# A change to a kernel

A Trainium2 kernel in Tile. Each change is traced through the code before it is run; then its result is given, and at the end why.

## The inputs

From the reference program:

~~~python
D_MODEL = 1024
BATCH = 1
SEQ = 256
DEPTH = 2
GRID_W = 64
CTX_LEN = 256
N_MIXERS = 3
D_FF = 4 * D_MODEL
DEEPNORM_ALPHA = (2 * DEPTH) ** 0.25
DEEPNORM_BETA = (8 * DEPTH) ** -0.25
LN_EPS = 1e-5
RMS_EPS = 1e-6
GLA_HEADS = 4
GLA_DK = D_MODEL // 2
GLA_DV = D_MODEL
GLA_HK = GLA_DK // GLA_HEADS
GLA_HV = GLA_DV // GLA_HEADS
GLA_RANK = 16
GLA_GATE_NORM = 16.0
GLA_CHUNK = 64
GLA_IN = 2 * GLA_DK + 2 * GLA_DV + 2 * GLA_RANK
SSD_DI = 2 * D_MODEL
SSD_HEADDIM = 64
SSD_HEADS = SSD_DI // SSD_HEADDIM
SSD_GROUPS = 8
SSD_REP = SSD_HEADS // SSD_GROUPS
SSD_STATE = 128
SSD_CONV = 5
SSD_CHUNK = 64
SSD_GN = SSD_GROUPS * SSD_STATE
SSD_CONV_DIM = SSD_DI + 2 * SSD_GN
SSD_IN = SSD_DI + SSD_CONV_DIM + 2 * SSD_HEADS
HY_ORDER = 2
HY_SHORT = 3
HY_EMB = 33
HY_FW = 64
HY_DECAY_TARGET = 1e-2
HY_FAST_DECAY = 0.3
HY_SLOW_DECAY = 1.5
HY_FILTER_GAIN = 0.05
HEAD_DIM = 64
ROPE_BASE = 10000.0
EPS = 1e-6
NEG_INF = -1e30
Q_BLOCK = 128
NA_HEADS = 8
NA_WIN_R = 8
NA_WIN_C = 16
def setup_inputs(seed=0):
    out = dict(first_inputs(seed))
    for name, value in second_inputs(seed + 1).items():
        if name != "x":
            out[name + "_2"] = value
    return out
def setup_inputs(seed=0):
    import zlib
    import numpy as np
    out = dict(_drawn_inputs(seed))
    spreads = {}
    factors = {'gla_b_a2': 5.122,
     'gla_norm': 8.0,
     'ssd_conv_b': 8.0,
     'ssd_d': 8.0,
     'ssd_norm': 8.0,
     'na_rpb_2': 8.0,
     'na_q_g_2': 8.0,
     'na_k_g_2': 8.0,
     'mla_cq_g_2': 8.0,
     'mla_ckv_g_2': 6.794,
     'mla_q_g_2': 8.0,
     'mla_k_g_2': 8.0,
     'diff_q_g_2': 8.0,
     'diff_k_g_2': 8.0,
     'diff_lk1_2': 5.045,
     'diff_lq2_2': 8.0,
     'diff_lk2_2': 3.063,
     'diff_subln_g_2': 3.768}
    for name, (base, spread) in spreads.items():
        noise = np.random.default_rng([zlib.crc32(name.encode()), seed]).standard_normal(out[name].shape)
        drawn = base * np.exp(spread * noise) if base else spread * noise
        out[name] = __import__('jax').numpy.asarray(drawn.astype(out[name].dtype))
    for name, factor in factors.items():
        out[name] = (out[name] * factor).astype(out[name].dtype)
    return out
~~~

## The kernel

This version passes the check below. Parts that the changes do not touch are left out, as marked.

~~~python
import math
from collections import deque
from contextlib import ExitStack, contextmanager
import numpy as np
import concourse.bass as bass
import concourse.tile as tile
from concourse import mybir
from concourse.masks import make_identity
F32 = mybir.dt.float32
F32R = mybir.dt.float32r
I32 = mybir.dt.int32
U8 = mybir.dt.uint8
# ... lines 13 to 15 left out
PSUM = bass.MemoryType.PSUM
P = 128
# ... lines 18 to 36 left out
GPK = (1,)
# ... lines 38 to 68 left out
D = 1024
# ... lines 70 to 74 left out
def _tile_w(w, chunks, ku=None):
    kdim = w.shape[0]
    kb = kdim // P
    ku0 = ku
    out, c0 = [], 0
    for wd in chunks:
        ku = ku0 or _ku(kb, wd)
        blk = w[:, c0:c0 + wd].reshape(kb // ku, ku, P, wd).transpose(0, 2, 1, 3)
        out.append(np.ascontiguousarray(blk).reshape(-1))
        c0 += wd
    assert c0 == w.shape[1], (c0, w.shape)
# ... lines 86 to 94 left out
def _gla_masks():
# ... lines 96 to 98 left out
    for c in GLA_LEVELS:
        B = (p // (2 * c)) * 2 * c + c
        f.append(np.where(p >= B, (t >= B) & (t <= p), (t > p) & (t <= B - 1)))
        b.append(np.where(p < B, (t >= p) & (t <= B - 1), (t >= B) & (t < p)))
    f.append(t <= p)
    b.append(t >= p)
# ... lines 105 to 109 left out
    for li, c in enumerate(GLA_LEVELS[2:]):
        same = (j // (2 * c)) == (i // (2 * c))
        jh = (j // c) % 2
        ih = (i // c) % 2
        lv[:, 0, li] = same & (jh == 0) & (ih == 1)
        lv[:, 1, li] = same & (jh == 1) & (ih == 0)
# ... lines 116 to 119 left out
OFF2 = {n: (1024 * sum(w for _, w in IN2[:i]), IN2[i][1]) for i, (n, _) in enumerate(IN2)}
# ... lines 121 to 129 left out
def host_block2(A, I):
# ... lines 131 to 141 left out
    for l in range(2):
# ... lines 143 to 145 left out
        A[f"win2{l}"] = _tile_w(I["w_in_2"][l], [w for _, w in IN2])
# ... lines 147 to 189 left out
    ap[:, 0:16] = a[:, 0:16]
    ap[:, 32:48] = a[:, 16:32]
    A["gwa"] = np.ascontiguousarray(ap.reshape(8, P, 64).transpose(1, 0, 2)).reshape(-1)
    a2 = np.zeros((64, 512), np.float32)
    for d in range(2):
        a2[32 * d:32 * d + 16] = I["gla_w_a2"][0, d]
        a2[32 * d + 16] = I["gla_b_a2"][0, d]
    A["gwa2"] = a2
    A["gnorm"] = np.ascontiguousarray(I["gla_norm"])
    A["gwout"] = _tile_w(I["gla_w_out"][0], [512] * 2)
    w = I["ssd_w_in"][0]
    z, xbc, dt = np.split(w, [2048, 6144], axis=1)
    perm = []
    for g in range(8):
        perm += [np.arange(g * 256, (g + 1) * 256), 2048 + np.arange(g * 128, (g + 1) * 128),
                 3072 + np.arange(g * 128, (g + 1) * 128)]
    perm = np.concatenate(perm)
    cols = [dt]
    for g in range(8):
        cols += [xbc[:, perm[g * 512:(g + 1) * 512]], z[:, g * 256:(g + 1) * 256]]
    A["swin"] = _tile_w(np.concatenate(cols, 1), [64] + [512, 256] * 8)
    cw = np.concatenate([I["ssd_conv_w"][0], I["ssd_conv_b"]], 0)[:, perm]
    A["scw"] = np.ascontiguousarray(cw.reshape(6, 32, P).transpose(2, 1, 0))
    A["sdtb"] = np.ascontiguousarray(I["ssd_dt_bias"].reshape(1, 64))
    A["salog"] = np.ascontiguousarray(I["ssd_a_log"].reshape(1, 64))
    A["sd"] = np.ascontiguousarray(I["ssd_d"])
    A["snorm"] = _col(I["ssd_norm"][0])
    A["swout"] = _tile_w(I["ssd_w_out"][0], [512] * 2)
    m, s, lv, bd = _gla_masks()
    A["gm_f"], A["gm_b"] = m[0], m[1]
    t = np.arange(P)
    A["tri"] = np.concatenate([s[0], s[1], t[:, None] <= t[None], t[:, None] >= t[None]], 1).astype(np.float32)
    A["gmlv"] = lv
    host_block2(A, I)
    A["gmbd"] = bd
    return A
class X:
    def __init__(self, mode):
        self.mode = mode
        self.h, self.l = [], []
class K:
    def __init__(self, tc, A, out, ctx, dbg=None):
        self.tc, self.nc, self.A, self.out, self.ctx = tc, tc.nc, A, out, ctx
        self.dbg = dbg or {}
# ... lines 234 to 239 stand in the diff
        self.n = 0
        nc = self.nc
        self.cst = ctx.enter_context(tc.tile_pool(name="cst", bufs=1))
        self.per = ctx.enter_context(tc.tile_pool(name="per", bufs=1))
        self.sb = None
        self.dr = ctx.enter_context(tc.tile_pool(name="dr", bufs=1, space=bass.MemoryType.DRAM))
        self.hs = [self.dr.tile([P, D], F32, name=f"hs{t}") for t in range(2)]
        self.psp = ctx.enter_context(tc.tile_pool(name="psp", bufs=1, space=PSUM))
        self.ident = self.cst.tile([P, P], F32, name="ident")
        make_identity(nc, self.ident)
        self.ones = self.cst.tile([P, P], F32, name="ones")
        nc.vector.memset(self.ones, 1.0)
        self.mhalf = self.cst.tile([P, 4], F32, name="mhalf")
        nc.vector.memset(self.mhalf, -0.5)
        self.sel = self.cst.tile([P, 8], F32, name="sel")
        nc.vector.memset(self.sel, 0.0)
        for g in range(4):
            nc.vector.tensor_copy(out=self.sel[32 * g:32 * g + 32, :], in_=self.ident[32 * g:32 * g + 32, 32 * g:32 * g + 8])
    @contextmanager
    def phase(self, name):
        old = self.sb
        with self.tc.tile_pool(name=name, bufs=1, reuse_waits="tile") as pool:
            self.sb = pool
            yield
        self.sb = old
    @contextmanager
    def prio(self, d):
        self.tc.cur_priority += d
        yield
        self.tc.cur_priority -= d
    def t(self, shape, tag, bufs=2, dt=F32):
        self.n += 1
        return self.sb.tile(list(shape), dt, name=f"{tag}_{self.n}", tag=tag, bufs=bufs)
    def tp(self, shape, tag, bufs=2, dt=F32):
        self.n += 1
        return self.per.tile(list(shape), dt, name=f"{tag}_{self.n}", tag=tag, bufs=bufs)
    def tx(self, shape, tag, dt):
        self.n += 1
        return self.xp.tile(list(shape), dt, name=f"{tag}_{self.n}", tag=tag, bufs=self.xbufs)
    def ta(self, shape, tag, bufs=2):
        self.n += 1
# ... lines 281 to 287 stand in the diff
    def rsqrt(self, v, n, tag="rsq"):
        nc = self.nc
        y = self.tp([P, 32], tag + "y", 2)[:, :n]
        if n <= POWN:
            nc.gpsimd.tensor_tensor(out=y, in0=v, in1=self.mhalf[:, :n], op=ALU.pow)
            return y
        w = self.tp([P, 32], tag + "w", 2)[:, :n]
        nc.vector.tensor_scalar(out=y.bitcast(I32), in0=v.bitcast(I32), scalar1=1, scalar2=None,
                                op0=ALU.logical_shift_right)
        nc.vector.tensor_scalar(out=y.bitcast(I32), in0=y.bitcast(I32), scalar1=-1, scalar2=0x5F3759DF,
                                op0=ALU.mult, op1=ALU.add)
        nc.vector.tensor_scalar(out=v, in0=v, scalar1=-0.5, scalar2=None, op0=ALU.mult)
        for _ in range(3):
            nc.vector.tensor_tensor(out=w, in0=y, in1=y, op=ALU.mult)
            nc.vector.tensor_tensor(out=w, in0=w, in1=v, op=ALU.mult)
            nc.vector.scalar_tensor_tensor(out=y, in0=w, scalar=1.5, in1=y, op0=ALU.add, op1=ALU.mult)
        return y
    def rows(self, ap1, n, tag, bufs=1):
        r = self.t([P, n], tag, bufs)
        self.nc.sync.dma_start(out=r, in_=ap1.partition_broadcast(P))
        return r
    def unit(self, w, off, ku, wd, mode):
        with self.prio(-self.wprio):
            return self._unit(w, off, ku, wd, mode)
    def _unit(self, w, off, ku, wd, mode):
        nc = self.nc
        n = ku * wd
        raw = self.tp([P, 1024], "wr", 3)
        nc.sync.dma_start(out=raw[:, :n], in_=w[off:off + P * n].rearrange("(p f) -> p f", p=P))
        if mode == "f4":
            return [(raw[:, i * wd:(i + 1) * wd],) for i in range(ku)]
        hi = self.tp([P, 1024], "wh", 2, F32R)
        lo = self.tp([P, 1024], "wl", 2, F32R)
        nc.scalar.copy(out=hi[:, :n], in_=raw[:, :n])
        eng = self.loeng
        if eng == "mix":
            self.nlo = getattr(self, "nlo", 0) + 1
            eng = LOMIX[self.nlo % len(LOMIX)]
        getattr(nc, eng).tensor_tensor(out=lo[:, :n], in0=raw[:, :n], in1=hi[:, :n].bitcast(F32), op=ALU.subtract)
        return [(hi[:, i * wd:(i + 1) * wd], lo[:, i * wd:(i + 1) * wd]) for i in range(ku)]
    def gemm(self, w, off, kb, wd, x, jobs):
        nc = self.nc
        banks, place = [], []
        ku = _ku(kb, wd)
        free = 0
        for kind, c0, nco, t0, nt, sink in jobs:
            nf = nt if kind == "F" else nco
            if free < nf:
                banks.append(dict(ps=self.ps("acc", 4), first=True, left=0))
                free = 512
            b = banks[-1]
            place.append((b, 512 - free, nf))
# ... lines 340 to 342 left out
        for g in range(ng):
# ... lines 344 to 346 left out
            for j0 in range(0, nj, step):
                for low in range(2):
                    for (kind, c0, nco, t0, nt, sink), (b, fo, nf) in zip(jobs[j0:j0 + step], place[j0:j0 + step]):
                        M = nco if kind == "F" else nt
                        o = b["ps"][:M, fo:fo + nf]
                        for i in range(ku):
                            k = g * ku + i
                            wv = parts[i][low][:, c0:c0 + nco]
                            for xp in (x.h[k],) if low else (x.h[k], x.l[k]):
# ... lines 356 to 359 left out
                                mm = nc.tensor.matmul(out=o, lhsT=wv if kind == "F" else xv, rhs=xv if kind == "F" else wv,
                                                      start=b["first"], stop=bool(fin and b["left"] == 0))
                                b["first"] = False
            self.anchor = mm.ins.name
            if self.rate:
                self.tick()
        for (kind, c0, nco, t0, nt, sink), (b, fo, nf) in zip(jobs, place):
# ... lines 367 to 369 left out
    def grow_x(self, x, nk, n):
        for _ in range(nk):
            x.h.append(self.tx([P, n], "xh", F32R if x.mode == "r3" else F32))
            if x.mode == "r3":
                x.l.append(self.tx([P, n], "xl", F32R))
# ... lines 375 to 377 left out
    def put_x(self, x, k, ps, affine=None, t0=0):
        nc = self.nc
        n = x.h[k].shape[1]
        if affine is None:
            h = x.h[k][:, t0:t0 + ps.shape[1]]
            nc.scalar.copy(out=h, in_=ps)
            if x.mode == "r3":
                nc.vector.tensor_tensor(out=x.l[k][:, t0:t0 + ps.shape[1]], in0=ps, in1=h.bitcast(F32), op=ALU.subtract)
            return
        if x.mode == "r3" and all(bi == 0.0 for *_, bi in affine):
            for c0, c1, sc, _ in affine:
                h = x.h[k][:, c0:c1]
                nc.scalar.mul(out=h, in_=ps[:, c0:c1], mul=sc)
                nc.vector.scalar_tensor_tensor(out=x.l[k][:, c0:c1], in0=ps[:, c0:c1], scalar=sc, in1=h.bitcast(F32),
# ... lines 392 to 394 left out
        for c0, c1, sc, bi in affine:
            nc.scalar.activation(out=f[:, c0:c1], in_=ps[:, c0:c1], func=AF.Identity, scale=sc, bias=bi)
# ... lines 397 to 399 left out
    def transposed(self, x, src, affine_of=None, k0=0):
        nc = self.nc
        nt = len(src)
        for i in range(src[0].shape[1] // P):
# ... lines 404 to 406 left out
            self.put_x(x, k0 + i, p[:, :nt * P], None if affine_of is None else affine_of(k0 + i))
# ... lines 408 to 414 left out
        nc.scalar.activation(out=th, in_=x, func=AF.Tanh, scale=0.5)
        nc.vector.scalar_tensor_tensor(out=th, in0=th, scalar=1.0, in1=x, op0=ALU.add, op1=ALU.mult)
        nc.vector.tensor_scalar(out=s[:, :, 6:8], in0=th, scalar1=0.5, scalar2=None, op0=ALU.mult)
        return s
    def ada_chunk(self, w, ch, s, bt, dst, plus, early, group):
        nc = self.nc
        off = ch * 1024 * 512
        b = bt[:, ch * 4:ch * 4 + 4]
        tag = ("ps", 3) if early else self.bgtag
        first, n = group["p"] is None, group["n"]
        i = len(group["dst"])
        group["dst"].append((dst, b, plus))
        for half in range(2):
            x = self.t([P, 2048], "wst", 7) if early else self.ta([P, 2048], "wrd", 1)
            for j in range(2):
                o = off + (2 * half + j) * P * 1024
                src = w[o:o + P * 1024].rearrange("(p f) -> p f", p=P)
                d = nc.sync.dma_start(out=x[:, j * 1024:(j + 1) * 1024], in_=src)
                if not early:
                    self.not_before(d)
            if group["p"] is None:
                group["p"] = self.ps(*tag)
            p = group["p"]
            mms = []
            for g in range(4):
                mms.append(nc.tensor.matmul(
                    out=p[32 * g:32 * g + 32, :], lhsT=s[:, half * 4 + g, 6 - 2 * i:38 - 2 * i],
                    rhs=x[:, g * 512:(g + 1) * 512], start=first and half == 0, stop=i == n - 1 and half == 1))
            self.tc.add_manual_dep(mms[0].ins, d.ins.name, mybir.DependencyInfo(
                mybir.DependencyClass.Sync, mybir.DependencyReason.DATA), reason="starts with the others")
        if i < n - 1:
            yield PEY
            return
        r = self.ta([P, 512], "adac", 2)
        nc.scalar.copy(out=r, in_=p)
        p = self.ps(*tag)
        for j in range(4):
            nc.tensor.matmul(out=p[:, 2 * n * j:2 * n * j + 2 * n], lhsT=r[:, j * P:(j + 1) * P], rhs=self.sel[:, :2 * n],
                             start=j == 0, stop=j == 3)
        for i, (dst, b, plus) in enumerate(group["dst"]):
            for si, d in dst:
                nc.vector.scalar_tensor_tensor(out=d, in0=p[:, 0:8 * n].rearrange("p (j s) -> p s j", j=4)[:, 2 * i + si, :],
                                               scalar=plus, in1=b, op0=ALU.add, op1=ALU.add)
        yield PEY
    def not_before(self, x):
# ... lines 460 to 472 stand in the diff
            dst = [(si, res[si][:, half * 4:half * 4 + 4]) for si in sets]
            self.bg.append(self.ada_chunk(w, 2 * m + half, s, bt, dst, plus, early, group or self.group(1)))
        return res
    def group(self, n):
        return dict(n=n, p=None, dst=[])
    def tick(self):
        self.owed = min(self.owed + self.rate, 8)
        while self.owed > 0 and self.bg:
            self.owed -= self.step()
    def step(self):
        n = next(self.bg[0], 0)
        if n == 0:
            self.bg.popleft()
        return n
    def finish(self, n):
        while len(self.bg) > n:
            self.step()
    def row_of(self, col, tag="row", bufs=4):
        return self.row_load(self.col_to_dram(col), tag, bufs)
    def row_load(self, d, tag="row", bufs=4, eng="sync"):
        r = self.t([P, D], tag, bufs)
        getattr(self.nc, eng).dma_start(out=r, in_=d.rearrange("k p -> (k p)").partition_broadcast(P))
        return r
    def col_to_dram(self, col, bank=("ps", 3)):
        nc = self.nc
        self.n += 1
        d = self.dr.tile([KD, P], F32, name=f"rowd{self.n}")
        p = self.ps(*bank)
        nc.tensor.transpose(p[:KD, :P], col, self.ident)
        t = self.tp([KD, P], "rowt", NRW)
        nc.scalar.copy(out=t, in_=p[:KD, :P])
        nc.sync.dma_start(out=d, in_=t)
        return d
    def row_halves(self, col):
        nc = self.nc
        d = self.col_to_dram(col)
        res = []
        for c in range(2):
            res.append(self.t([P, 512], "btg", NBTG))
            nc.sync.dma_start(out=res[c], in_=d[4 * c:4 * c + 4, :].rearrange("k p -> (k p)").partition_broadcast(P))
        return res
    def stats(self, r, t, half):
        if t not in self.st:
            self.st[t] = self.tp([P, 2, 6], "lnst", 4)
        self.nc.vector.bn_stats(out=self.st[t][:, half, :], in_=r[t][:, half * 512:(half + 1) * 512])
    def norm(self, r, ts, out=None):
# ... lines 519 to 521 left out
        for i, t in enumerate(ts):
# ... lines 523 to 528 left out
        for i, t in enumerate(ts):
            o = r[t] if out is None else out[i]
# ... lines 531 to 541 left out
    def fill_x(self, x, r, c0, cols):
        nc = self.nc
        sc, bi = cols
        for k in range(KD):
# ... lines 546 to 548 left out
            h = x.h[k][:, c0:c0 + 256]
# ... lines 550 to 555 left out
            if x.mode == "r3":
                nc.scalar.copy(out=h, in_=f)
                nc.vector.tensor_tensor(out=x.l[k][:, c0:c0 + 256], in0=f, in1=h.bitcast(F32), op=ALU.subtract)
    def gain(self, r, i, eng=None, after=False):
        eng = eng or getattr(self.nc, GAINENG)
        g, b = self.rows(self.A["lng"][i, :], D, "row", 4), self.rows(self.A["lnb"][i, :], D, "row", 4)
        for x in r:
            o = eng.tensor_tensor(out=x, in0=x, in1=g, op=ALU.mult)
            if after:
                self.not_before(o)
            eng.tensor_tensor(out=x, in0=x, in1=b, op=ALU.add)
    def mod_cols(self, sh, sc1, i):
        nc = self.nc
        if i is None:
# ... lines 570 to 577 left out
    def ffn(self, l, h, u, gates, mode, between=None, later=None):
# ... lines 579 to 581 left out
        acc = [self.t([P, D], "facc", nt) for _ in range(nt)]
# ... lines 583 to 585 left out
        for q in range(4):
# ... lines 587 to 589 left out
            for c in range(2):
                def sink(p, k, c0, hx=hx):
                    n = p.shape[1]
                    cs = slice(c0, c0 + n)
# ... lines 594 to 606 left out
                for c0, m0 in parts:
                    jobs = [("F", m * P, P, c0, m0, (lambda p, k=c * 4 + m: sink(p, k, c0))) for m in range(4)]
                    with self.lo_on(LOENG if len(parts) == 2 and c0 == 0 else "vector"):
                        o = self.gemm(A[f"w1{l}"], off1, KD, 512, u, jobs)
                off1 = o
                if later is not None and q == c == 0:
                    later()
            for c in range(2):
                if nt == 4 and 2 * q + c >= FSTOP:
                    self.rate = 0
                def sink2(p, t):
# ... lines 618 to 621 left out
                    elif q < 3:
# ... lines 623 to 633 left out
                if q == 3 and c == 1 and between is not None:
# ... lines 635 to 641 left out
    def gla(self, u, mode):
        nc, A = self.nc, self.A
        msk = []
        for d, nm in enumerate(("gm_f", "gm_b")):
# ... lines 646 to 649 left out
            msk.append(mr)
# ... lines 651 to 672 left out
        def project(h):
            nonlocal off
            self.rate = GRATE[h]
            qT = self.t([P, 512], "gq", 2)
            kT = self.t([P, 512], "gk", 2)
# ... lines 678 to 685 left out
            jobs = [("F", 0, P, 0, 512, lambda p: nc.scalar.mul(out=qT, in_=p, mul=128 ** -0.5)),
                    ("F", P, P, 0, 512, lambda p: nc.scalar.copy(out=kT, in_=p))]
# ... lines 688 to 691 left out
            return qT, kT, v, sg
        def decay(h):
            hs = slice(h * P, (h + 1) * P)
            hi, lo = [], []
            for d in range(2):
                if h % 2:
                    hi.append(self.tx([P, 512], "xh", F32R))
                    lo.append(self.tx([P, 512], "xl", F32R))
                else:
                    hi.append(self.t([P, 512], "glah", 2, F32R))
                    lo.append(self.t([P, 512], "glal", 2, F32R))
# ... lines 703 to 708 left out
            e = [self.tp([P, 512], "xtmp", 2) for _ in range(2)]
# ... lines 710 to 720 left out
        def states(la, kT, v):
            kdt = self.t([P, 6, P], "gkd", 1)
            kd = {}
            pd = [self.ps(), self.ps()]
            for n, (d, t) in enumerate(((0, 0), (0, 1), (0, 2), (1, 1), (1, 0), (1, 3))):
                for i, x in enumerate(la[d][t]):
                    nc.tensor.matmul(out=pd[d][:, n % 3 * P:n % 3 * P + P], lhsT=strict[:, d * P:(d + 1) * P], rhs=x,
                                     start=i == 0, stop=i == 1)
                kd[d, t] = kdt[:, n, :]
            for d in range(2):
                nc.scalar.activation(out=kdt[:, 3 * d:3 * d + 3, :], in_=pd[d][:, :384].rearrange("p (n c) -> p n c", c=P),
                                     func=AF.Exp, scale=1.0 / 16)
            pk = self.ps()
            for t in range(4):
                nc.tensor.transpose(pk[:, t * P:(t + 1) * P], kT[:, t * P:(t + 1) * P], self.ident)
            pe = self.ps()
            nst = ((0, 1), (0, 2), (1, 0), (1, 3))
            for n, (d, t) in enumerate(nst):
                for i, x in enumerate(la[d][t]):
                    nc.tensor.matmul(out=pe[:, 2 * n:2 * n + 2], lhsT=x, rhs=onesr, start=n == 0 and i == 0,
                                     stop=n == 3 and i == 1)
            et = self.t([P, 8], "get", 2)
            nc.scalar.activation(out=et, in_=pe[:, :8], func=AF.Exp, scale=1.0 / 16)
            S = [[None] * 4, [None] * 4]
            for d, order in ((0, (0, 1, 2)), (1, (1, 0, 3))):
                nxt = {0: 1, 1: 2, 2: 3} if d == 0 else {1: 0, 0: 3, 3: 2}
                prev = None
                for t in order:
                    kx = self.t([P, P], "gkx", 3)
                    nc.vector.tensor_tensor(out=kx, in0=pk[:, t * P:(t + 1) * P], in1=kd[d, t], op=ALU.mult)
                    pkv = self.ps()
                    nc.tensor.matmul(out=pkv[:, :256], lhsT=kx, rhs=v[:, t, :], start=True, stop=True)
                    s = self.t([P, 256], "gS", 6)
                    if prev is None:
                        nc.scalar.copy(out=s, in_=pkv[:, :256])
                    else:
                        n = nst.index((d, t))
                        nc.vector.scalar_tensor_tensor(out=s, in0=prev, scalar=et[:, 2 * n:2 * n + 1], in1=pkv[:, :256],
                                                       op0=ALU.mult, op1=ALU.add)
                    prev = s
                    S[d][nxt[t]] = s
            return S
        def factors(t, d, la, S, qT, kT, after=None):
            tt = slice(t * P, (t + 1) * P)
# ... lines 765 to 777 stand in the diff
            QE = E[:, 256:1024].rearrange("p (l c) -> p l c", c=P)
            made = [(nc.gpsimd if d in GPK else nc.vector).tensor_tensor(out=KE, in0=QE[:, 0:5], in1=ks[:, None, :].to_broadcast([P, 5, P]), op=ALU.mult)]
            made.append(nc.vector.tensor_tensor(out=QE, in0=QE, in1=qs[:, None, :].to_broadcast([P, 6, P]), op=ALU.mult))
            for li, c in ((0, 64), (1, 32)):
                xv = E[:, li * P:(li + 1) * P].rearrange("p (n h c) -> p n h c", h=2, c=c)
                for hf in range(2):
                    src = qs if hf == 1 - d else ks
                    made.append((nc.gpsimd if d in GPX else nc.vector).tensor_tensor(
                        out=xv[:, :, hf, :], in0=xv[:, :, hf, :],
                        in1=src.rearrange("p (n h c) -> p n h c", h=2, c=c)[:, :, hf, :], op=ALU.mult))
# ... lines 788 to 812 stand in the diff
            nc.scalar.copy(out=AT, in_=pa[:, 0:P])
            lv = self.t([P, 320], "glv", 2)
            nc.vector.tensor_tensor(out=lv, in0=pa[:, P:448], in1=lvm, op=ALU.mult)
            R = self.t([P, 32], "gR", 2)
            nc.vector.tensor_reduce(out=R, in_=lv.rearrange("p (l c) -> p c l", c=32), axis=AX.X, op=ALU.add)
            made = nc.vector.copy_predicated(AT.rearrange("p (a b) -> p a b", a=4), bd.rearrange("p (a b) -> p a b", a=4),
# ... lines 819 to 828 stand in the diff
            return mm
        def close(h, osb, ss, sg, t0=0, t1=4):
            s = ss[:, t0:t1]
            nc.vector.tensor_scalar(out=s, in0=s, scalar1=1.0 / 256, scalar2=1e-6, op0=ALU.mult, op1=ALU.add)
            rs = self.rsqrt(s, t1 - t0)
            for t in range(t0, t1):
                nc.vector.scalar_tensor_tensor(out=osb[:, t, :], in0=osb[:, t, :], scalar=rs[:, t - t0:t - t0 + 1],
                                               in1=sg[:, t, :], op0=ALU.mult, op1=ALU.mult)
            if t0 == 0:
                self.grow_x(og, 2, 512)
            for i in range(2):
                p = self.ps()
                for t in range(t0, t1):
                    nc.tensor.transpose(p[:, (t - t0) * P:(t - t0 + 1) * P], osb[:, t, i * P:(i + 1) * P], self.ident)
                self.put_x(og, 2 * h + i, p[:, :(t1 - t0) * P], None, t0 * P)
        la = decay(0)
        qT, kT, v, sg = project(0)
        S = states(la, kT, v)
        f = [factors(0, d, la, S, qT, kT) for d in range(2)]
        for h in range(4):
            ss = self.t([P, 4], "gss", 2)
            osb = self.t([P, 4, 256], "go", 1)
            for t in range(4):
                if t == GST and h < 3:
                    with self.prio(-GSP):
                        S2 = states(la2, nxt[1], nxt[2])
                now, f = f, []
                nxt_f = (t + 1, la, S, qT, kT) if t < 3 else (0, la2, S2, *nxt[:2]) if h < 3 else None
                with self.prio(-GPRIO):
                    pa, mm = products(t, now, qT, kT)
                    if nxt_f:
                        f.append(factors(nxt_f[0], 0, *nxt_f[1:], mm))
                    mm = attend(t, now, pa, S, v, osb, ss)
                    if nxt_f:
                        f.append(factors(nxt_f[0], 1, *nxt_f[1:], mm))
                if h == 3 and GCL and t == 1:
                    close(h, osb, ss, sg, 0, 2)
                if t == 0 and h < 3:
                    la2 = decay(h + 1)
                if t == 1 and h < 3:
                    nxt = project(h + 1)
            with self.prio(CLP if h == 3 else 0):
                close(h, osb, ss, sg, 2 if h == 3 and GCL else 0)
            if h < 3:
                la, S, (qT, kT, v, sg) = la2, S2, nxt
        return og
    def ssd_dt(self, u):
# ... lines 876 to 879 left out
        xb, r = (self.t([P, 4, P], "sM", 3)[:, :, :64] for _ in range(2))
# ... lines 881 to 883 left out
        w = [self.t([P, 4, P], "srt", NRT, F32R).rearrange("p r c -> p (r c)") for _ in range(2)]
# ... lines 885 to 887 left out
        for c0 in (0, 256):
            p = self.ps("acc", 4)
            for k in range(KD):
                for i, (a, b) in enumerate(((0, u.h), (0, u.l), (1, u.h))):
                    nc.tensor.matmul(out=p[:64, :256], lhsT=w[a][:, k * 64:(k + 1) * 64], rhs=b[k][:, c0:c0 + 256],
                                     start=k == i == 0, stop=k + 1 == KD and i == 2)
            nc.scalar.copy(out=sb[:64, c0:c0 + 256], in_=p[:64, :256])
# ... lines 895 to 899 left out
        e, q = (self.t([P, 4, P], "sL", 2)[:, :, :64] for _ in range(2))
# ... lines 901 to 922 left out
        for n, (terms, d) in enumerate(zip(plan, dirs)):
            for i, (m, t) in enumerate(terms):
# ... lines 925 to 929 left out
        for n, t in enumerate((0, 1, 2, 0, 1, 3)):
# ... lines 931 to 933 left out
    def ssd(self, u, mode):
# ... lines 935 to 950 left out
        def bc(a, n=64):
            return a[:, :, None].to_broadcast([P, a.shape[1], n])
# ... lines 953 to 958 left out
        for g in range(8):
            hs = slice(g * 4, g * 4 + 4)
            xc = []
            def conv(p, j, s0, g=g, xc=xc):
                ns = p.shape[1] // 256
# ... lines 964 to 967 left out
                for tap in (0, 1, 3, 4):
                    o0, o1 = max(0, 2 - tap), 256 - max(0, tap - 2)
                    i0, i1 = o0 + tap - 2, o1 + tap - 2
                    nc.vector.scalar_tensor_tensor(out=c[:, :, o0:o1], in0=pv[:, :, i0:i1], scalar=w[:, tap:tap + 1],
# ... lines 972 to 974 left out
                if j == len(xc):
                    xc.append(self.t([P, 2, 256], "sxc", 8))
# ... lines 977 to 1004 left out
            for t in range(4):
# ... lines 1006 to 1010 left out
                btok.append(b)
                px = p[:, 0:256].rearrange("p (r c) -> p r c", c=64)
                for n, tt in enumerate((0, 1, 2, 0, 1, 3)):
                    if tt == t:
# ... lines 1015 to 1017 left out
                if t >= 2:
# ... lines 1019 to 1022 left out
                    xd.append((x, w))
            S = [[None, None], [None, None]]
# ... lines 1025 to 1043 left out
            for t in range(2):
# ... lines 1045 to 1051 left out
                for d in range(2):
                    for i, x in enumerate((dah.bitcast(F32), dal)):
# ... lines 1054 to 1109 left out
    def out_resid(self, w, kb, x, h, gates, fac=None, between=None):
        nc = self.nc
        nt = len(h)
        res = [self.t([P, D], "yacc", nt) for _ in range(nt)]
        off = 0
        self.wprio = OWP[nt == 2]
        todo = []
        pool = fac is None and ORP
# ... lines 1118 to 1120 left out
        for c in range(2):
            cs = slice(c * 512, (c + 1) * 512)
            def sink(p, t, c=c, cs=cs):
                if fac is None:
# ... lines 1125 to 1137 left out
                hc = h[t][c] if isinstance(h[t], list) else h[t][:, cs]
# ... lines 1139 to 1142 left out
            if ORS and between is not None:
                todo.append((off, jobs))
                off += kb * P * 512
                continue
            if c == 1 and between is not None:
# ... lines 1148 to 1151 left out
        if todo:
            for o, jobs in todo:
                self.gemm(w, o, kb, 512, x, jobs[:2])
            between(res)
            for o, jobs in todo:
# ... lines 1157 to 1159 left out
    def block1(self, mode="r3", upto=99):
# ... lines 1161 to 1172 left out
        def load_x(tag, eng="sync"):
            xt = []
            for t in range(4):
# ... lines 1176 to 1178 left out
                xt.append(x)
# ... lines 1180 to 1199 left out
        with self.phase("gla"):
# ... lines 1201 to 1205 left out
            self.rate, self.bgtag = 0, ("aps", 1)
        with self.phase("ffn0"):
# ... lines 1208 to 1229 left out
            r = self.ffn(0, r, u, gates0, mode, between0, lambda r=r: self.gain(r, 0, after=True))
# ... lines 1231 to 1240 left out
        with self.phase("ffn1"):
# ... lines 1242 to 1244 left out
            for c in range(2):
                cs = slice(c * 512, (c + 1) * 512)
                g, b = (self.ta([P, 512], "adac", 2) for _ in range(2))
                nc.sync.dma_start(out=g, in_=A["lng"][1, cs].partition_broadcast(P))
                nc.sync.dma_start(out=b, in_=A["lnb"][1, cs].partition_broadcast(P))
                for t in range(2):
# ... lines 1251 to 1254 left out
                    h[t].append(x)
# ... lines 1256 to 1262 left out
            with self.tc.tile_pool(name="xpf", bufs=1, reuse_waits="tile") as self.xp:
# ... lines 1264 to 1273 left out
            y = [self.ty() for _ in range(4)]
# ... lines 1275 to 1283 left out
    def ctx_norm(self):
        nc = self.nc
        self.yt = [self.dr.tile([P, 256], F32, name=f"yt{k}") for k in range(KD)]
        y = [self.t([P, D], "yctx", 2) for _ in range(2)]
# ... lines 1288 to 1322 left out
    def open_xp2(self):
        self.xbufs = XB2
        e = self.ctx.enter_context
        self.xp = e(self.tc.tile_pool(name="xp2", bufs=1, reuse_waits="tile", side="right"))
        self.yp = e(self.tc.tile_pool(name="yp", bufs=1, reuse_waits="tile", side="right"))
    def ty(self):
        self.n += 1
        return self.yp.tile([P, D], F32, name=f"by_{self.n}", tag="by", bufs=4)
    def b_mod(self, l):
        am = self.am2[l]
        res = []
        for si in range(2):
            c = self.tp([P, KD], "bsc", 4)
            self.nc.vector.tensor_tensor(out=c, in0=am[1][si], in1=self.ng2[l], op=ALU.mult)
            res.append((c, am[0][si]))
        return res
    def b_norm_to_x(self, u, y, c0, cols):
        self.b_norm(y)
        self.fill_x(u, y, c0, cols)
    def b_norm(self, y):
        nc = self.nc
        xa = self.tp([P, 2, 2], "bxa", 2)
        for t in range(2):
            for half in range(2):
                sq = self.tp([P, 512], "xtmp", 2)
                nc.scalar.activation(out=sq, in_=y[t][:, half * 512:(half + 1) * 512], func=AF.Square,
                                     accum_out=xa[:, half, t:t + 1])
# ... lines 1350 to 1360 left out
    def gt(self, src, width, n, sink, bank=("acc", 4)):
        nc = self.nc
        for j in range(n):
            p = self.ps(*bank)
            for t, x in enumerate(src):
# ... lines 1366 to 1378 left out
    def lo_on(self, eng, keep=False):
        old = self.loeng, self.rate
# ... lines 1381 to 1384 left out
        self.loeng, self.rate = old
# ... lines 1386 to 1389 left out
    def take_heads(self, p, raw, ss, i, g, dim):
        nc = self.nc
        if raw is not None:
# ... lines 1393 to 1401 left out
    def rope(self, v, tab, half):
        nc = self.nc
        g = v.shape[1]
        c = tab[:, None, 0:half].to_broadcast([P, g, half])
        s = tab[:, None, half:2 * half].to_broadcast([P, g, half])
        a, b = v[:, :, 0:half], v[:, :, half:2 * half]
        w = self.t([P, 128], "brw", 1) if g * half == 64 else self.t([P, 512], "brx", NBRX)
        w = [w[:, i * g * half:(i + 1) * g * half].rearrange("p (g d) -> p g d", d=half) for i in range(2)]
# ... lines 1410 to 1415 left out
    def groups(self, toks):
        toks = list(toks)
        g = [[i for i, t in enumerate(toks) if t < 2]] if toks[0] < 2 else []
        return g + [[i] for i, t in enumerate(toks) if t >= 2]
    def split(self, p, sc):
        nc = self.nc
        r, n = p.shape
# ... lines 1423 to 1429 left out
    def scores(self, q, k, rows, g):
        nk = 512 // len(g)
        p = self.ps()
        for n, i in enumerate(g):
            for m, (a, b) in enumerate(((0, 0), (0, 1), (1, 0))):
# ... lines 1435 to 1458 left out
    def pv(self, e, g, vs, o):
        n = len(g)
        pt = self.e_transposed(e, n)
        for i, t in enumerate(g):
# ... lines 1463 to 1465 left out
    def b_qk(self, l, name, toks, u, raw, gain, rope=None, split=False, ctx=None):
        nc = self.nc
        toks = list(toks)
# ... lines 1469 to 1472 left out
        if ctx is not None:
# ... lines 1474 to 1479 left out
        def fin():
            rs = self.head_rs(ss, 8 * len(toks), 64)
            for i, t in enumerate(toks):
                w = self.scale_heads(raw[i], rs, i, 8, 64)
                if rope is not None:
# ... lines 1485 to 1489 left out
            def sink(j, p):
                res.append(self.split(p, gain[1] if rope is not None else self.gc[:, gain:gain + 1]))
# ... lines 1492 to 1494 left out
    def b_v(self, l, name, u, split=False):
        v = [self.t([P, 512], "bv", 8) for _ in range(4)]
        rest = self.b_in(l, name, range(4), u, lambda p, t: self.nc.scalar.copy(out=v[t], in_=p), split)
        return (rest, v) if split else v
    def units(self, n, toks):
        gs = self.groups(toks)
        return [(j, g, g is gs[0], g is gs[-1]) for j in range(n) for g in gs]
    def ahead(self, units, first, second):
        todo = None
        for x in units:
            r = first(*x)
            if todo is not None:
                second(*todo[0], todo[1])
            todo = (x, r)
        second(*todo[0], todo[1])
    def b_soft_core(self, n, toks, head, v, res, c0, bias=None):
        nc = self.nc
        sums, acc = {}, {}
        def first(j, g, new, end):
# ... lines 1514 to 1517 left out
            if bias is not None and toks[g[0]] >= 2:
# ... lines 1519 to 1531 left out
        def second(j, g, new, end, es):
            if new:
                acc[j] = self.ps("aps", 1)
            po = acc[j]
            n = len(g)
            pts = [self.e_transposed(e, n) for e in es]
            for i in range(4 // n):
                for h in range(2):
                    hs = slice((2 * (c0 + j) + h) * 64, (2 * (c0 + j) + h + 1) * 64)
                    nc.tensor.matmul(out=po[64 * h:64 * h + 64, g[0] * P:(g[0] + n) * P], lhsT=v[i][:, hs],
                                     rhs=pts[h][:, i * n * P:(i + 1) * n * P], start=i == 0, stop=i == 4 // n - 1)
            if end:
                self.tcopy(res[c0 + j][:, :len(toks) * P], po[:, :len(toks) * P])
        self.ahead(self.units(n, toks), first, second)
    def b_na_core(self, l, ops, toks):
        qT, kT, v = ops
        res = [self.t([P, 512], "bo", 8) for _ in range(4)]
        hp = [slice(64 * h, 64 * h + 64) for h in range(2)]
        self.b_soft_core(4, toks, lambda j, h: (qT[j], kT[j], hp[h]), v, res, 0,
# ... lines 1551 to 1558 left out
    def b_lora(self, l, name, toks, u, raw, nk, g0, mode, kr=None):
        nc = self.nc
        toks = list(toks)
        dim = nk * P
        ss = self.t([P, 32], "bss", 4)
        def sink(p, t):
# ... lines 1565 to 1568 left out
            if kr is not None:
# ... lines 1570 to 1582 left out
    def mla_fin(self, name, raw, ss, toks, gain, scale):
        nc = self.nc
        rs = self.head_rs(ss, 4 * len(toks), 96)
        for i, t in enumerate(toks):
# ... lines 1587 to 1590 left out
        res = []
        def sink(j, p):
            res.append(self.split(p, scale))
        self.gt(raw[:len(toks)], 96, 4, sink, GTB[name])
        return res
    def b_mla_q(self, l, half, x, raw, toks):
        toks = list(toks)
# ... lines 1598 to 1600 left out
        self.gemm(self.A[f"wuq{l}"], half * 384 * 384, 3, 384, x, jobs)
        return lambda: self.mla_fin(f"q{half}", raw, ss, toks, 0, 96 ** -0.5)
    def b_mla_kv(self, l, half, x, raw, kr, v):
        nc = self.nc
        ss = self.t([P, 32], "bss", 4)
        def sink(p, t):
# ... lines 1607 to 1610 left out
            nc.scalar.copy(out=v[t][:, half * 256:half * 256 + 256].rearrange("p (h d) -> p h d", d=64),
# ... lines 1612 to 1617 left out
        self.gemm(self.A[f"wukv{l}"], half * 256 * 512, 2, 512, x, jobs)
        return lambda: self.mla_fin(f"k{half}", raw, ss, list(range(4)), 96, 1.0)
    def b_mla_core(self, half, ops, toks, res):
        qT, kT, v = ops
        self.b_soft_core(2, toks, lambda j, h: (qT[2 * j + h], kT[2 * j + h], slice(0, 96)), v, res, 2 * half)
    def b_diff_core(self, l, ops, toks):
        nc = self.nc
        qT, kT, v = ops
        nt = len(toks)
        res = [self.t([P, 512], "bo", 8) for _ in toks]
        ss = self.t([P, 32], "bsd", 1)
        acc = {}
        def first(h, g, new, end):
# ... lines 1631 to 1634 left out
            for m in range(2):
                hp = slice(64 * m, 64 * m + 64)
                pair.append(self.scores(qT[h], kT[h], hp, g))
# ... lines 1638 to 1647 left out
        def second(h, g, new, end, e):
            if new:
                acc[h] = self.ps("aps", 1)
            po = acc[h]
            self.pv(e, g, [x[:, h * P:(h + 1) * P] for x in v], lambda i: po[:, i * P:(i + 1) * P])
            if not end:
                return
            for i in range(nt):
                o = res[i][:, h * P:(h + 1) * P]
                nc.scalar.copy(out=o, in_=po[:, i * P:(i + 1) * P])
# ... lines 1658 to 1665 left out
    def b_zt(self, l, b, u, toks):
# ... lines 1667 to 1669 left out
        res = [self.t([P, 512], "btg", NBTG)[:, :n] for _ in range(4)]
# ... lines 1671 to 1687 left out
    def b_gate(self, o, sz):
        for a, b in zip(o, sz):
            a = a[:, :b.shape[1]]
# ... lines 1691 to 1708 left out
    def b_merge(self, l, b, c, u, toks, x, y, tg=None):
        nc = self.nc
        tg = tg or self.b_gm(l, b, c, u, toks)
        def sink(p, i):
            ys = y[i][:, c * 512:(c + 1) * 512]
            g = tg[i]
            if b == 0:
                nc.vector.scalar_tensor_tensor(out=ys, in0=g, scalar=1.0, in1=p, op0=ALU.add, op1=ALU.mult)
            else:
                nc.vector.scalar_tensor_tensor(out=g, in0=g, scalar=1.0, in1=p, op0=ALU.add, op1=ALU.mult)
                nc.vector.tensor_tensor(out=ys, in0=ys, in1=g, op=ALU.add)
# ... lines 1720 to 1743 left out
    def block2(self, mode="r3", upto=99):
# ... lines 1745 to 1748 left out
        if not hasattr(self, "first2"):
            self.open_xp2()
            y, u = [self.ty() for _ in range(4)], self.new_x(mode, KD, 512)
# ... lines 1752 to 1757 left out
        with self.phase("b2"):
# ... lines 1759 to 1764 left out
            for l in range(2):
# ... lines 1766 to 1799 left out
                mv = [self.t([P, 512], "bv", 8) for _ in range(4)]
                o1 = [self.t([P, 512], "bo", 8) for _ in range(4)]
# ... lines 1802 to 1813 left out
                raw = [self.t([P, 512], "braw", 4) for _ in range(4)] if BRAW else yb
# ... lines 1815 to 1844 left out
                def part(ts):
                    for c in range(2):
                        cs = slice(c * 512, (c + 1) * 512)
                        def sink(p, t):
# ... lines 1849 to 1854 left out
                            if l == 0:
                                getattr(nc, Q3).dma_start(out=self.x2[1][t][:, cs], in_=r)
                                self.dump(f"x2_{t}_{c}", r)
# ... lines 1858 to 1861 left out
                if l == 0:
                    ynew = [self.ty() for _ in range(4)]
# ... lines 1864 to 1870 left out
    def setup2(self):
        A, nc = self.A, self.nc
        xd = [[A["ctx2"][t * P:(t + 1) * P, :] for t in range(2)], []]
        for l in range(2):
            for t in range(2 if l == 0 else 4):
                xd[l].append(self.dr.tile([P, D], F32, name=f"x2_{l}_{t}"))
        self.x2 = xd
        self.ng2, self.bt2 = [], []
        for l in range(2):
            g = self.cst.tile([P, KD], F32, name=f"ng2{l}")
            nc.scalar.dma_start(out=g, in_=A[f"ng2{l}"])
            self.ng2.append(g)
            b = self.cst.tile([P, 24], F32, name=f"adabc2{l}")
            nc.scalar.dma_start(out=b, in_=A[f"adabc2{l}"])
            self.bt2.append(b)
# ... lines 1886 to 1894 left out
    def xacc(self, half, t):
        if half == 0 and t == 0:
            self.xa = self.t([P, 2, 4], "bxa", 2)
        return self.xa[:, half, t:t + 1]
    def gt2(self, x, src, half):
        n = len(src) * P
        self.gt([r[:, half * 512:(half + 1) * 512] for r in src], P, 4,
                lambda j, p: self.put_x(x, 4 * half + j, p, [(0, n, 0.5, 0.0)]), ("ps", 3))
def build(tc, A, out, dbg=None, **kw):
    with ExitStack() as ctx:
        k = K(tc, A, out, ctx, dbg)
        k.xbufs = 16
        upto = kw.get("upto", 99)
        with tc.tile_pool(name="adap", bufs=1) as k.adap:
            k.xstack = ExitStack()
            k.xp = k.xstack.enter_context(tc.tile_pool(name="xp1", bufs=1, side="right"))
# ... lines 1911 to 1921 left out
def kernel(**inputs):
# ... lines 1923 to 1926 left out
    A = {k[3:]: nc.dram_tensor(k, v.shape, mybir.dt.from_np(v.dtype), kind="ExternalInput").ap()
# ... lines 1928 to 1933 left out
~~~

## The check

Each version is built for the chip and then run in the instruction-level simulator with its race detector on. The run must end, and the outputs must be finite and agree with the reference within bounds. A version can fail by a data race, a semaphore race, a deadlock, NaN or inf, wrong values, a read of memory that it has not written, or a refusal by the build. The simulator fills memory that was never written with NaN and refuses most reads of bytes that still belong to an earlier tile. Tile gives a tile its slot at its first write; tiles of one tag take their slots in the order in which the code first writes them, while other ready work may be reordered; a deadlock over slots is found when the kernel is built. The race detector takes semaphore waits and drains, with what follows from them, as order. Queue order serves between TensorE's matmuls and transposes, except in the row-tile case below; on another engine it does not order a compute instruction's write after an earlier compute instruction's read, whatever the distance. It also counts as data races, when nothing orders them, two engines on one PSUM bank and 32-partition quadrant, reads included; two matmuls from different row tiles of one tiling mode into one bank and quadrant; and two Pool instructions in which different Q7 cores both read or both write the same 16 partitions, the cores being counted from each operand's start partition. A wait on an engine's compute instruction covers its earlier compute instructions. Most reads of SBUF or PSUM bytes last written under another tensor's name are refused, padding included.

## Change 1, to the kernel above

~~~diff
--- before.py
+++ after.py
@@ -234,6 +234,7 @@
         self.bg = deque()
         self.rate, self.owed, self.anchor = 0, 0, None
         self.st = {}
+        self.banks, self.before = {}, {}
         self.loeng = "vector"
         self.bgtag = ("aps", 1)
         self.wprio = WPRIO
@@ -281,7 +282,11 @@
         return self.adap.tile(list(shape), F32, name=f"{tag}_{self.n}", tag=tag, bufs=bufs)
     def ps(self, tag="ps", bufs=3, shape=(P, 512)):
         self.n += 1
-        return self.psp.tile(list(shape), F32, name=f"{tag}_{self.n}", tag=tag, bufs=bufs)
+        p = self.psp.tile(list(shape), F32, name=f"{tag}_{self.n}", tag=tag, bufs=bufs)
+        ring = self.banks.setdefault(tag, [])
+        ring.append((p, p[:].tensor.name))
+        self.before[id(p)] = ring[-1 - bufs][1] if len(ring) > bufs else None
+        return p
     def dump(self, name, ap):
         if name in self.dbg:
             self.nc.sync.dma_start(out=self.dbg[name], in_=ap)
@@ -460,13 +465,27 @@
         if self.anchor is not None:
             self.tc.add_manual_dep(x.ins, self.anchor, mybir.DependencyInfo(
                 mybir.DependencyClass.NoSync, mybir.DependencyReason.SCHED_ONLY), reason="not ahead of its unit")
-    def wait_for(self, x, *ys):
-        for y in ys:
-            self.tc.add_manual_dep(x.ins, y.ins.name, mybir.DependencyInfo(
+    def names(self, args, name):
+        return any(hasattr(a, "bass_ap") and a.bass_ap.tensor.name == name for a in args)
+    def last_users(self, p):
+        old, res = self.before.get(id(p)), {}
+        if old is None:
+            return []
+        for i in reversed(self.nc.cur_bb.bb.instructions):
+            if i.engine == mybir.EngineType.PE:
+                if self.names(i.outs, old):
+                    break
+            elif i.engine not in res and self.names(i.ins, old):
+                res[i.engine] = i
+        return list(res.values())
+    def run(self, mms, tiles=(), made=(), after=None):
+        for y in [m.ins for m in made] + [i for p in tiles for i in self.last_users(p)]:
+            self.tc.add_manual_dep(mms[0].ins, y.name, mybir.DependencyInfo(
                 mybir.DependencyClass.Sync, mybir.DependencyReason.DATA), reason="starts with the others")
-    def follows(self, x, y):
-        self.tc.add_manual_dep(x.ins, y.ins.name, mybir.DependencyInfo(
-            mybir.DependencyClass.NoSync, mybir.DependencyReason.SCHED_ONLY), reason="order of a run")
+        for a, b in zip([after] + mms if after is not None else mms, mms if after is not None else mms[1:]):
+            self.tc.add_manual_dep(b.ins, a.ins.name, mybir.DependencyInfo(
+                mybir.DependencyClass.NoSync, mybir.DependencyReason.SCHED_ONLY), reason="order of a run")
+        return mms[-1]
     def ada(self, w, m, s, bt, sets, tag, plus=0.0, early=False, group=None):
         res = {si: self.cst.tile([P, KD], F32, name=f"{tag}_{m}_{si}") for si in sets}
         for half in range(2):
@@ -765,13 +784,8 @@
             qs, ks = qT[:, tt], kT[:, tt]
             E = self.t([P, 1024], "gE", 3)
             ps = [self.ps() for _ in range(2)]
-            for half in (1, 0):
-                for i, x in enumerate(la[d][t]):
-                    mm = nc.tensor.matmul(out=ps[half], lhsT=x, rhs=msk[d][:, half * 512:(half + 1) * 512],
-                                          start=i == 0, stop=i == 1)
-                    if after is not None:
-                        self.follows(mm, after)
-                    after = mm
+            self.run([nc.tensor.matmul(out=p, lhsT=x, rhs=msk[d][:, half * 512:(half + 1) * 512], start=i == 0, stop=i == 1)
+                      for half, p in enumerate(ps) for i, x in enumerate(la[d][t])], (), (), after)
             for half, p in enumerate(ps):
                 nc.scalar.activation(out=E[:, half * 512:(half + 1) * 512], in_=p, func=AF.Exp, scale=1.0 / 16)
             KE = self.t([P, 5, P], "gKE", 3)
@@ -788,25 +802,24 @@
             return E, KE, QE, (made[0], made[-1])
         def products(t, f, qT, kT):
             tt = slice(t * P, (t + 1) * P)
-            pa = self.ps("aps", 1)
+            pa, mms = self.ps("aps", 1), []
             for i in range(2):
-                mm = nc.tensor.matmul(out=pa[:, 0:P], lhsT=kT[:, tt], rhs=qT[:, tt], start=i == 0, stop=i == 1)
-                if i == 0:
-                    self.wait_for(mm, *f[0][3], *f[1][3])
+                mms.append(nc.tensor.matmul(out=pa[:, 0:P], lhsT=kT[:, tt], rhs=qT[:, tt], start=i == 0, stop=i == 1))
             for d, (E, KE, QE, _) in enumerate(f):
                 for li in range(5):
                     for b in range(4):
                         bs = slice(b * 32, b * 32 + 32)
                         c0 = P + (d * 5 + li) * 32
-                        nc.tensor.matmul(out=pa[bs, c0:c0 + 32], lhsT=KE[:, li, bs], rhs=QE[:, li, bs],
-                                         start=True, stop=True)
+                        mms.append(nc.tensor.matmul(out=pa[bs, c0:c0 + 32], lhsT=KE[:, li, bs], rhs=QE[:, li, bs],
+                                                    start=True, stop=True))
                 for li, c in ((0, 64), (1, 32)):
                     for n in range(P // (2 * c)):
                         b0 = n * 2 * c
                         j0, i0 = (b0, b0 + c) if d == 0 else (b0 + c, b0)
-                        mm = nc.tensor.matmul(out=pa[j0:j0 + c, i0:i0 + c], lhsT=E[:, li * P + j0:li * P + j0 + c],
-                                         rhs=E[:, li * P + i0:li * P + i0 + c], start=True, stop=True)
-            return pa, mm
+                        mms.append(nc.tensor.matmul(
+                            out=pa[j0:j0 + c, i0:i0 + c], lhsT=E[:, li * P + j0:li * P + j0 + c],
+                            rhs=E[:, li * P + i0:li * P + i0 + c], start=True, stop=True))
+            return pa, self.run(mms, [pa], f[0][3] + f[1][3])
         def attend(t, f, pa, S, v, osb, ss):
             qdec = [f[d][2][:, 5, :] for d in range(2)]
             AT = self.t([P, P], "gAT", 2)
@@ -819,10 +832,8 @@
                                              R[:, None, :].to_broadcast([P, 4, 32]))
             po = self.ps()
             todo = [(qdec[d], S[d][t]) for d in range(2) if S[d][t] is not None] + [(AT, v[:, t, :])]
-            for i, (a, b) in enumerate(todo):
-                mm = nc.tensor.matmul(out=po[:, :256], lhsT=a, rhs=b, start=i == 0, stop=i == len(todo) - 1)
-                if i == 0:
-                    self.wait_for(mm, made)
+            mm = self.run([nc.tensor.matmul(out=po[:, :256], lhsT=a, rhs=b, start=i == 0, stop=i == len(todo) - 1)
+                           for i, (a, b) in enumerate(todo)], (), [made])
             nc.scalar.copy(out=osb[:, t, :], in_=po[:, :256])
             sq = self.t([P, 256], "gsq", 1)
             nc.scalar.activation(out=sq, in_=osb[:, t, :], func=AF.Square, accum_out=ss[:, t:t + 1])
~~~

### Trace

1. The hunks in order.
 - `__init__`: adds the dicts `self.banks` and `self.before`.
 - `ps`: keeps each PSUM tile in a per-tag ring with its tensor name, and records the name of the tile `bufs` places earlier.
 - Helpers: `wait_for` and `follows` go; `names`, `last_users` and `run` come.
 - `factors`: two `ps` banks, four matmuls, now half 0 before half 1.
 - `products`: the `aps` bank (1 slot); all matmuls are collected, then chained, with waits on the first.
 - `attend`: two or three matmuls into `po`, now chained.
 No shape, pool, tag or buffer count changes.

2. `ps` bookkeeping. With `bufs=1` the first `aps` call gives a ring of length 1. `len(ring) > bufs` is false, so `before` is None. On the second call the length is 2 and `ring[-2]` is the first tile, the one whose slot is taken. For tag `ps` with `bufs=3`, the fourth call has length 4 and `ring[-4]` is the first. Could `id(p)` be reused by a later object? The ring holds every `p`, so no id is freed. Both dicts are set beside `self.st`, ahead of the pools and any `ps` call.

3. `last_users`. It walks the trace backwards and stops at the last TensorE write of `old`. On the way it keeps, per other engine, the latest instruction reading `old`. For product t=1, `old` is the `pa` of t=0. Its printed readers are `nc.scalar.copy(out=AT, in_=pa[:, 0:P])` and the Vector `tensor_tensor(out=lv, in0=pa[:, P:448], ...)`. The result is one ScalarE and one VectorE instruction, both traced in `attend(t=0)`. Could the scan return an instruction later than `mms[0]`? It runs after the product matmuls are traced, but those write the new tile's name and read SBUF, so they match nothing. `old`'s readers in the list were traced before.

4. Could that wait close a cycle? `mms[0]` of t=1 waits for the copy and `lv` of t=0, which depend on the t=0 products and on SBUF slots. With one `aps` slot, `pa` of t=1 can be written only after those reads anyway. The edge repeats an order that the slot reuse already requires. If `old` came from `ada_chunk` (`bgtag` is initially `("aps", 1)`), the readers would be its ScalarE copy or its Vector `scalar_tensor_tensor`, again earlier work. If a list were empty, the slot's own release would still order the reuse.

5. Attributes used: `nc.cur_bb.bb.instructions`, `i.outs`, `bass_ap`, `EngineType.PE`. `names` guards with `hasattr`, so an operand without that field gives False. Whether the instruction list is filled at tracing rests on the builder, which the printed lines do not show. An empty scan loses only the extra edges. This stays a small build risk.

6. `run`'s chain. With `after=None`, `zip(mms, mms[1:])` gives (0,1), (1,2), (2,3). With `after` set, `[after] + mms` against `mms` gives (after,0), (0,1), and so on, stopping at the shorter list. Every edge goes from an earlier traced matmul to a later one. In the main loop `products` is traced, then `factors(..., 0, ..., mm)`, then `attend`, then `factors(..., 1, ..., mm)`. Each `after` precedes its users, so the edges alone form no cycle.

7. `factors`, half order. The old loop was `for half in (1, 0)`; now `enumerate(ps)` gives 0 first. For half=0, `out=ps[0]` and the mask columns are 0:512; for half=1, `ps[1]` and 512:1024. The pairing of bank, mask and `E[:, half * 512:...]` is unchanged. In each bank i=0 carries `start`, i=1 `stop`, and the two are adjacent in the chain. Are slots at risk? First writes are now ps[0], ps[1], and the activations read ps[0], ps[1] in that order. Two of three slots are needed, each freed by its `Exp`, which needs only its own matmuls and an `E` slot. `after` is a products or attend matmul that does not need these banks. No cycle arises there.

8. `products`, the count. There are 2 opening matmuls; per direction 5*4=20 small ones plus 1 (c=64) plus 2 (c=32) = 23; total 48. The columns for d=1, li=4 are 128+9*32=416 to 448, inside 512. Could the `start=True` of a small matmul clear bits that another group needs? As the Trainium skill's "PSUM — Partial Sum Buffer" page states, `first_mm` clears bits, not data, over the bank and quadrants written. The only two-step group is the opening pair, and the chain puts both ahead of every small one. Each small one is a single matmul, so it overwrites its own columns. The opening pair doubles `kT.T @ qT`, but the c=64 and c=32 blocks of both directions overwrite the off-diagonal 32-blocks, and `copy_predicated` fixes the diagonal ones through `bd`. The change does not touch that call.

9. Row tiles in `products`. `KE[:, li, bs]` is [128, 32] and `E[:, ...]` is [128, c]: K is all 128 partitions, so no two matmuls come from different row tiles. Outputs at 32b, and at j0 = 0, 32, 64 or 96, choose column tiles only. "TensorE: Matmul & The Clock Gate" says matmuls start and complete in program order, so overlapping writes land in order.

10. Waits of `products`. Formerly `wait_for(mm, *f[0][3], *f[1][3])` on the first matmul; now `f[0][3] + f[1][3]`, a concatenation of two 2-tuples, on `mms[0]` through `m.ins`. These are the same four instructions: the KE multiply (Pool for d=1, since `GPK = (1,)`) and the last `xv` multiply of each direction. Does a matmul read `QE` or a middle `xv` piece unprotected? Those are tile reads, whose data dependencies Tile tracks; the four edges are additions. The NoSync edges join TensorE instructions only, so no cross-engine wait is replaced.

11. Readers against TensorE on `pa`'s bank. The ScalarE copy reads `pa[:, 0:P]` after writers of those columns, but small matmuls write other columns of the same bank. Could the copy run beside one? Tile keeps two engines in one bank ordered, and the copy is traced after all 48. ScalarE and VectorE reading the same bank are ordered by the same tracking.

12. `attend`. For t=0, h=0, `S[0][0]` is None, so `todo` has two entries: backward state and `AT`. `start` is at i=0, `stop` at the last. `made` is the `copy_predicated` instruction, passed as `[made]`, so `m.ins` exists. The first matmul waits for it as before; the chain fixes accumulation order. The returned `mms[-1]` is the instruction that `mm` was. For t=1 there are three entries, with the same result. This closes.

13. Removed names. Every printed use of `wait_for` and `follows` is replaced. Uses in the left-out lines cannot be seen. `run`, `names` and `last_users` collide with no printed attribute.

14. Weighing. No new operand, byte or engine appears; all added edges point backward in trace order. The riskiest addition is the `last_users` wait on `aps`; it is closed because the single slot already forces those reads first. What remains is the builder attributes and unseen uses of the removed names, a build refusal at most. The forecast is a pass.

Verdict before the run: it passes the check (chance of passing: 85 in 100).

### Result

The version passed the check.

## Why change 1 passed

A near version deadlocked:

~~~text
DeadlockException: Deadlock detected!
Tile gS_269_1404 (needed by I-1405, InstTensorScalarPtr from kernel.py::777) is waiting for a slot of tag 'gS' of pool 'gla' (bufs=6); all of that tag's slots are held by gS_140_732, gS_146_744, gS_257_1380, gS_260_1386, gS_263_1392, gS_266_1398.
Tile gv_337_1774 (needed by I-1988, InstTensorCopy from kernel.py::700) is waiting for a slot of tag 'gv' of pool 'gla' (bufs=2); all of that tag's slots are held by gv_200_1014, gv_96_473.
Tile acc_476_2536 (needed by I-2544, InstMatmult from kernel.py::365) is waiting for a slot of tag 'acc' of pool 'psp' (bufs=4); all of that tag's slots are held by acc_352_1864, acc_353_1865, acc_354_1866, acc_355_1867.
[cut]
~~~

From that version to this one:

~~~diff
--- before.py
+++ after.py
@@ -786,5 +786,5 @@
             ps = [self.ps() for _ in range(2)]
             self.run([nc.tensor.matmul(out=p, lhsT=x, rhs=msk[d][:, half * 512:(half + 1) * 512], start=i == 0, stop=i == 1)
-                      for half, p in enumerate(ps) for i, x in enumerate(la[d][t])], ps, (), after)
+                      for half, p in enumerate(ps) for i, x in enumerate(la[d][t])], (), (), after)
             for half, p in enumerate(ps):
                 nc.scalar.activation(out=E[:, half * 512:(half + 1) * 512], in_=p, func=AF.Exp, scale=1.0 / 16)
@@ -834,5 +834,5 @@
             todo = [(qdec[d], S[d][t]) for d in range(2) if S[d][t] is not None] + [(AT, v[:, t, :])]
             mm = self.run([nc.tensor.matmul(out=po[:, :256], lhsT=a, rhs=b, start=i == 0, stop=i == len(todo) - 1)
-                           for i, (a, b) in enumerate(todo)], [po], [made])
+                           for i, (a, b) in enumerate(todo)], (), [made])
             nc.scalar.copy(out=osb[:, t, :], in_=po[:, :256])
             sq = self.t([P, 256], "gsq", 1)
~~~

The easiest break is making a matmul wait for the readers of the tile `bufs` places earlier in its tag. `ring[-1 - bufs]` counts `ps()` calls, and a tile takes whichever slot is free. For `aps`, with one slot, the two coincide: the earlier tile must be read out before `pa` can be written. So the `[pa]` in `self.run(mms, [pa], f[0][3] + f[1][3])` adds no new order; the chain over `mms` only orders TensorE instructions among themselves.

For `ps`, with three slots, they differ. `states` for the next head ends with six `pkv` tiles. The two `factors` tiles that follow have the fourth and fifth three places back, and `po` has the sixth. The near version passed `ps` and `[po]`, so these matmuls waited for the readers of those tiles. The fifth's reader fits I-1405, an InstTensorScalarPtr needing gS_269, the fifth of the new names spaced by three. The slots it lacks are held by gS_140 and gS_146, likely `S[0][3]` and `S[1][3]`, whose last reader is `attend` at t=3. With `GST` at 3 (its value is not printed, but just two old `gS` slots still held fit it), that `attend` waited for the sixth `pkv` reader, which comes after I-1405: a cycle. The `gv` and `acc` waits are likely consequences.

The passing `()` leaves only the slot wait. Two unread `pkv` tiles can hold two slots while the third serves `factors` and `po`, so `attend` frees `gS`. The rule comes from the code and Tile's slot handling; the message shows the `gS` block.

On a chip. No chip run of this version is shown, and a pass in the simulator leaves that open.

The trace in hindsight. The forecast was right. Step 4 decided it: with one `aps` slot, the wait repeats an order that reuse already requires. Step 7 cleared the `ps` tiles without looking at unread `pkv` tiles or the six `gS` slots, where the near version locked. Its "Two of three slots are needed" is more than the code requires: each bank is freed by its own `Exp`, so one slot can serve both in turn.

Step 12 is false: "For t=1 there are three entries". `nxt` for d=1 is `{1: 0, 0: 3, 3: 2}`, so `S[1][1]` stays None and t=1 has two entries; t=2 and t=3 have three.

Steps 5 and 13 rested on builder attributes and left-out uses of the removed names; the build's acceptance shows that no attribute read without the `hasattr` guard was missing and that no removed name was called. That the scan finds instructions is shown by the near version, whose added waits come from it.

To carry over. When a change makes a tile's first write wait for the readers of the tile `bufs` calls earlier, check that this is the tile whose slot must be reused (certain here with one slot). With several slots, follow those readers to any other tag's slot that only a later user of the new tile, or of a tile of its tag first written after it, can free.
